# A change to a kernel

A Trainium2 kernel in Tile for eight cores. Each change is traced through the code before it is run; then its result is given, and at the end why.

## The inputs

From the reference program:

~~~python
D_MODEL = 1024
BATCH = 1
SEQ = 256
DEPTH = 2
GRID_W = 64
N_MEM = 256
HEAD_DIM = 64
NORM_EPS = 1e-6
MEM_HEADS = 4
MEM_DIM = MEM_HEADS * HEAD_DIM
MIX_DIM = D_MODEL - MEM_DIM
NA_HEADS = MIX_DIM // HEAD_DIM
NA_WIN_H = 8
NA_WIN_W = 16
NA_QBLK_W = 16
NA_KBLK_W = NA_QBLK_W + NA_WIN_W
NA_IN = 3 * MIX_DIM + MEM_DIM
GLA_HEADS = 4
GLA_DK = MIX_DIM // 2 // GLA_HEADS
GLA_DV = MIX_DIM // GLA_HEADS
GLA_GATE_RANK = 16
GLA_TAU = 16.0
GLA_CHUNK = 64
GLA_IN = 2 * GLA_HEADS * GLA_DK + 2 * MIX_DIM + 2 * GLA_GATE_RANK + MEM_DIM
N_GROUPS = 4
EXPERTS_PER_GROUP = 8
N_EXPERTS = N_GROUPS * EXPERTS_PER_GROUP
TOP_K = 2
EXPERT_FF = 512
MOE_BLOCK = 256
N_NA_LAYERS = (DEPTH + 1) // 2
N_GLA_LAYERS = DEPTH // 2
kernel_name = "hybrid_na_gla_hmoe_encoder"
_drawn_inputs = setup_float32
def setup_float32(seed: int = 0) -> dict:
    key = jax.random.key(0)
    ks = jax.random.split(key, 21)
    nrm = lambda k, shape, s: jax.random.normal(k, shape, jnp.float32) * s
    D = D_MODEL
    return {
        "x": nrm(ks[0], (BATCH, SEQ, D), 1.0),
        "mem": nrm(ks[1], (BATCH, N_MEM, D), 1.0),
        "mem_norm": 1.0 + nrm(ks[2], (D,), 0.02),
        "final_norm": 1.0 + nrm(ks[3], (D,), 0.02),
        "norm_mix": 1.0 + nrm(ks[4], (DEPTH, D), 0.02),
        "norm_ffn": 1.0 + nrm(ks[5], (DEPTH, D), 0.02),
        "w_mem_kv": nrm(ks[6], (DEPTH, D, 2 * MEM_DIM), D ** -0.5),
        "w_out": nrm(ks[7], (DEPTH, D, D), D ** -0.5),
        "na_w_in": nrm(ks[8], (N_NA_LAYERS, D, NA_IN), D ** -0.5),
        "na_rpb": nrm(ks[9], (N_NA_LAYERS, NA_HEADS, 2 * NA_WIN_H - 1, 2 * NA_WIN_W - 1), 0.1),
        "gla_w_in": nrm(ks[10], (N_GLA_LAYERS, D, GLA_IN), D ** -0.5),
        "gla_gate_up": nrm(ks[11], (N_GLA_LAYERS, 2, GLA_GATE_RANK, GLA_HEADS * GLA_DK), GLA_GATE_RANK ** -0.5),
        "gla_gate_bias": nrm(ks[12], (N_GLA_LAYERS, 2, GLA_HEADS * GLA_DK), 0.1),
        "gla_out_norm": 1.0 + nrm(ks[13], (N_GLA_LAYERS, GLA_DV), 0.02),
        "moe_w_group": nrm(ks[14], (DEPTH, D, N_GROUPS), D ** -0.5),
        "moe_b_group": nrm(ks[15], (DEPTH, N_GROUPS), 0.01),
        "moe_w_router": nrm(ks[16], (DEPTH, D, N_EXPERTS), D ** -0.5),
        "moe_b_router": nrm(ks[17], (DEPTH, N_EXPERTS), 0.01),
        "moe_w1": nrm(ks[18], (DEPTH, N_EXPERTS, D, EXPERT_FF), D ** -0.5),
        "moe_w3": nrm(ks[19], (DEPTH, N_EXPERTS, D, EXPERT_FF), D ** -0.5),
        "moe_w2": nrm(ks[20], (DEPTH, N_EXPERTS, EXPERT_FF, D), EXPERT_FF ** -0.5),
    }
def setup_float32(seed=0):
    import zlib
    import numpy as np
    out = dict(_drawn_inputs(seed))
    spreads = {}
    factors = {'mem_norm': 8.0,
     'final_norm': 27.043,
     'moe_b_group': 29.672,
     'na_rpb': 4.206,
     'gla_gate_up': 4.6,
     'gla_gate_bias': 8.0,
     'gla_out_norm': 31.44,
     'moe_b_router': 8.0,
     'norm_ffn': 2.672}
    for name, (base, spread) in spreads.items():
        noise = np.random.default_rng([zlib.crc32(name.encode()), seed]).standard_normal(out[name].shape)
        drawn = base * np.exp(spread * noise) if base else spread * noise
        out[name] = __import__('jax').numpy.asarray(drawn.astype(out[name].dtype))
    for name, factor in factors.items():
        out[name] = (out[name] * factor).astype(out[name].dtype)
    return out
def setup_inputs():
    return {k: jnp.asarray(v).astype(jnp.bfloat16) for k, v in setup_float32(0).items()}
~~~

## The kernel

This version passes the check below. Parts that the changes do not touch are left out, as marked.

~~~python
import numpy as np
from concourse import mybir
import concourse.bass as bass
A8 = ("core_a", "core_b", "hbm")
BF, F32, F16 = mybir.dt.bfloat16, mybir.dt.float32, mybir.dt.float16
AF = mybir.ActivationFunctionType
OP = mybir.AluOpType
X = mybir.AxisListType.X
G8 = [list(range(8))]
EPS = 1e-6
NEG = -30000.0
def input_shard_spec():
    return {
        "moe_w1": (None, A8, None, None),
        "moe_w3": (None, A8, None, None),
        "moe_w2": (None, A8, None, None),
        "w_out": (None, None, A8),
        "moe_w_group": (None, A8, None),
        "moe_w_router": (None, A8, None),
    }
def _consts():
    i = np.arange(128)
# ... lines 23 to 28 left out
    U = (i[:, None] < i[None, :]).astype(np.float32)
    iota = np.tile(np.arange(32, dtype=np.float32)[None, :] - 64.0, (128, 1))
    blk = (i[:, None] // 32 == np.arange(4)[None, :]).astype(np.float32)
    after = (c[None, :] >= i[:, None] % 64).astype(np.float32)
    before = (c[None, :] <= i[:, None] % 64).astype(np.float32)
# ... lines 34 to 37 left out
def kernel(tc, ins, outs):
    with tc.manual_schedule():
        _program(tc, ins, outs)
def _program(tc, ins, outs):
    nc = tc.nc
    V, S, P, T, SY = nc.vector, nc.scalar, nc.gpsimd, nc.tensor, nc.sync
    ET = mybir.EngineType
    ENGINES = [ET.PE, ET.Activation, ET.DVE, ET.SP, ET.Pool]
    SYNC = mybir.DependencyInfo(mybir.DependencyClass.Sync, mybir.DependencyReason.DATA)
# ... lines 47 to 49 left out
    with (
        tc.tile_pool(name="sb", bufs=1) as sb,
        tc.tile_pool(name="wt", bufs=4) as wt,
        tc.tile_pool(name="ps", bufs=8, space=bass.MemoryType.PSUM) as pp,
    ):
        def t(shape, dt, name, tag=None):
            return sb.tile(shape, dt, name=name, tag=tag or name)
        def ps(shape, dt, name):
            return pp.tile(shape, dt, name=name, tag="ps")
        wz = t([128, 512], BF, "wz")
        V.memset(wz[:], 0.0)
        def warm(n):
            w = ps([128, 512], F32, "w")
            for _ in range(n):
                T.matmul(w[:], wz[:, 0:128], wz[:], start=True, stop=True)
        xm = t([128, 2, 2, 1024], BF, "xm")
        x, mem = xm[:, 0], xm[:, 1]
        CA = t([128, 448], BF, "CA")
        CB = t([128, 292], BF, "CB")
# ... lines 69 to 72 left out
        S.dma_start(out=CA[:, 0:320], in_=dca[:, :])
# ... lines 74 to 121 left out
        after, before = CB[:, 164:228], CB[:, 228:292]
        onesb = t([128, 128], BF, "onesb")
        MU = t([128, 2, 256], BF, "MU")
        W1, W3, W2 = {}, {}, {}
        flight = []
        DEPTH = 4
        def wload(dst, src, after=None):
            d = SY.dma_start(out=dst, in_=src)
            if after is not None:
                tc.add_manual_dep(d.ins, after.ins.name, SYNC, reason="load behind the exchange")
            if len(flight) >= DEPTH:
                tc.add_manual_dep(d.ins, flight[-DEPTH].name, SYNC, reason="bounded weight loads in flight")
            flight.append(d.ins)
        def load_experts(l, after=None):
            for nm, D in (("w1", W1), ("w3", W3)):
                for e in range(4):
                    D[l, e] = wt.tile([128, 8, 512], BF, name=nm)
# ... lines 139 to 143 left out
            for e in range(4):
                W2[l, e] = wt.tile([128, 4, 1024], BF, name="w2")
# ... lines 146 to 162 left out
        def load_mixer_kv(after):
            wload(wl[:, :, 192:448], glw[:, :, bass.ds(hd * 192 + 768, 256)], after)
            wload(wl[:, :, 448:544], glw[:, :, bass.ds(pid * 96 + 1536, 96)])
            wload(wo1[:], w1o.rearrange("(p k) f -> p k f", k=8))
# ... lines 167 to 208 left out
        XH = t([128, 2, 8, 256], F16, "XH")
        XL = t([128, 2, 8, 256], F16, "XL")
        def rsqrt(dst, src, n):
            S.activation(dst, src, AF.Ln, bias=epst[:], scale=1.0 / n)
            S.activation(dst, dst, AF.Exp, scale=-0.5)
        def hilo(k2, a, g, hi, lo):
            xp = ps([128, 2, 256], F32, "xp")
            for kk in range(2):
                k = 2 * k2 + kk
                for i in range(2):
                    T.matmul(xp[:, kk, 128 * i:128 * i + 128], a[:, i, 128 * k:128 * k + 128], ident, start=True, stop=True)
            for kk in range(2):
                k = 2 * k2 + kk
                S.activation(hi[:, k], xp[:, kk], AF.Copy, scale=g[:, k:k + 1])
            for kk in range(2):
                k = 2 * k2 + kk
                V.scalar_tensor_tensor(lo[:, k], xp[:, kk], g[:, k:k + 1], hi[:, k], OP.mult, OP.subtract)
# ... lines 226 to 234 left out
        bias = t([128, 2, 2, 256], BF, "bias", "bias")
# ... lines 236 to 243 left out
        V.tensor_copy(rss[:], rs4[:, bass.ds(hi6v * 2, 2)])
        def own(a, k, c0, c1):
            return a[:, bass.ds(hi6t, 1), k, c0:c1].rearrange("p a f -> p (a f)")
        q_ps = ps([128, 256], F32, "q_ps")
        for k in range(8):
            T.matmul(q_ps[:], wq[:, k], XH[:, 0, k], start=(k == 0), stop=False)
            T.matmul(q_ps[:], wq[:, k], XL[:, 0, k], start=False, stop=(k == 7))
        k_ps = ps([128, 256], F32, "k_ps")
        for k in range(8):
            T.matmul(k_ps[:], wkk[:, k], own(XH, k, 0, 256), start=(k == 0), stop=False)
            T.matmul(k_ps[:], wkk[:, k], own(XL, k, 0, 256), start=False, stop=(k == 7))
        v_ps = [ps([128, 128], F32, "v_ps") for i in range(2)]
        def v_proj(i):
            for k in range(8):
                T.matmul(v_ps[i][:], own(XH, k, 128 * i, 128 * i + 128), wv[:, k], start=(k == 0), stop=False)
                T.matmul(v_ps[i][:], own(XL, k, 128 * i, 128 * i + 128), wv[:, k], start=False, stop=(k == 7))
        v_proj(0)
        def bcrow(cols, name):
            p = ps([128, 256], F32, name + "_ps")
            for i in range(2):
                T.matmul(p[:, 128 * i:128 * i + 128], cols[:, i:i + 1].to_broadcast([128, 128]), identf[:], start=True, stop=True)
            return p
        bcs_ps = bcrow(rss[:], "bcs")
        bcx_ps = bcrow(rsx, "bcx")
# ... lines 268 to 273 left out
        S.copy(bcs[:], bcs_ps[:])
        S.activation(bcx[:], bcx_ps[:], AF.Copy, scale=0.125)
        V.tensor_tensor(kT[:], k_ps[:], bcs[:], OP.mult)
        V.tensor_tensor(qT[:], q_ps[:], bcx[:], OP.mult)
# ... lines 278 to 280 left out
        for h in range(2):
            hh = slice(64 * h, 64 * h + 64)
            for qt in range(2):
                T.matmul(s_ps[h][:, qt], qT[hh, 128 * qt:128 * qt + 128], kT[hh, :], start=True, stop=False)
                T.matmul(s_ps[h][:, qt], Js[:], bias[:, h, qt], start=False, stop=True)
        v_proj(1)
        nm = [t([128, 2], F32, f"nm{h}") for h in range(2)]
        sm = [t([128, 2], F32, f"sm{h}") for h in range(2)]
        pr_ = [t([128, 2, 256], F32, f"pr{h}") for h in range(2)]
        p16 = [t([128, 2, 256], F16, f"p16{h}") for h in range(2)]
        pt = [t([128, 2, 256], F16, f"pt{h}") for h in range(2)]
        for h in range(2):
            V.tensor_reduce(nm[h][:], s_ps[h][:], X, OP.max, negate=True)
        for h in range(2):
            for qt in range(2):
                S.activation(pr_[h][:, qt], s_ps[h][:, qt], AF.Exp, bias=nm[h][:, qt:qt + 1], accum_out=sm[h][:, qt:qt + 1])
            S.activation(v0[:, h], v_ps[h][:], AF.Copy, scale=rss[:, h:h + 1])
        def norm_transpose(h):
            V.reciprocal(sm[h][:], sm[h][:])
            for qt in range(2):
                V.tensor_scalar(p16[h][:, qt], pr_[h][:, qt], sm[h][:, qt:qt + 1], None, OP.mult)
            tp = [ps([128, 256], F16, "tp") for kt in range(2)]
            for kt in range(2):
                for qt in range(2):
                    T.transpose(tp[kt][:, 128 * qt:128 * qt + 128], p16[h][:, qt, 128 * kt:128 * kt + 128], ident16[:])
            S.copy(pt[h][:, 0], tp[0][:])
            V.tensor_copy(pt[h][:, 1], tp[1][:])
        o_ps = ps([128, 256], F32, "o_ps")
        def pv(h):
            hh = slice(64 * h, 64 * h + 64)
            for kt in range(2):
                T.matmul(o_ps[hh, :], v0[:, kt, hh], pt[h][:, kt], start=(kt == 0), stop=(kt == 1))
# ... lines 313 to 317 left out
        S.copy(att0[:], o_ps[:])
        class Exchange:
            def __init__(self, outs):
                self.cm = tc.collective(replica_groups=G8, shared_outs=outs, sems=len(outs))
                self.cc, self.n = self.cm.__enter__(), 0
            def send(self, *moves):
                incs = []
                for dst, src, kw in moves:
                    sem = self.cc.sems[self.n]
                    self.n += 1
                    incs.append((sem, self.cc.remote_dma_broadcast_einops(dst, src, remote_sem=sem, **kw), dst))
                for sem, inc, dst in incs:
                    self.cc.wait_inc(sem, inc, acquire=[dst])
            def close(self):
                self.cm.__exit__(None, None, None)
        GATHER = dict(repeat="R p f -> S p R f")
        SCATTER = dict(rearrange="R p S f -> S p R f")
        ROWS = dict(repeat="R (q k) f -> S (R q) k f", sizes={"k": 8})
        def mixer_exchange(l, att_all, parts):
            pall = t([128, 8, 26], F32, f"pall{l}", "Tpall")
            xall = t([128, 8, 256], F16, f"xall{l}", "sh")
            mall = t([128, 8, 10], BF, f"mall{l}", "Tmall")
            return Exchange([att_all[z] for z in parts] + [pall[:], xall[:], mall[:]]), pall, xall, mall
        att_all = t([128, 8, 256], F16, "att_all0", "XL")
        xc, pall, xall, mall = mixer_exchange(0, att_all, [slice(0, 128)])
        xc.send((att_all[:], att0[:], ROWS))
        xs = t([128, 2, 128], BF, "xs")
        V.tensor_copy(xs[:], x[:, :, bass.ds(pidv * 128, 128)])
# ... lines 346 to 350 left out
        for l in range(2):
            V.tensor_scalar(gwr[:, l], wrt[:, l], gslf[:, l:l + 1], None, OP.mult)
        def mixer_tail(l, xc, pall, xall, att_all, wo, res, resT, yrecv, maps):
            pT = ps([128, 256], F32, "pT")
            pN = ps([128, 2, 128], F32, "pN")
            if l == 0:
                for i in range(2):
                    T.matmul(pT[:, 128 * i:128 * i + 128], xs[:, i], ident, start=(i == 0), stop=False, skip_group_check=True)
                T.matmul(pN[:].rearrange("p a b -> p (a b)"), ident, xs[:].rearrange("p a b -> p (a b)"), start=True, stop=False, skip_group_check=True)
            else:
                T.matmul(pT[:], identf[:], resT[:], start=True, stop=False, skip_group_check=True)
                T.matmul(pN[:].rearrange("p a b -> p (a b)"), identf[:], res[:].rearrange("p a b -> p (a b)"), start=True, stop=False, skip_group_check=True)
                for i in range(2):
                    for r in range(8):
                        T.matmul(pN[:, i], maps[:, r, 128 * i:128 * i + 128], yrecv[:, r], start=False, stop=False, skip_group_check=True)
            if l == 0:
                warm(6)
            for c in range(8):
                T.matmul(pT[:], wo[:, c], att_all[:, c], start=False, stop=(c == 7), skip_group_check=True)
            x1T = t([128, 256], F32, f"x1T{l}", "x1T0")
            sq = t([128, 256], F32, f"sq{l}", "Tsq")
            S.copy(x1T[:], pT[:])
            S.activation(sq[:], pT[:], AF.Square)
            for i in range(2):
                for c in range(8):
                    T.matmul(pN[:, i], att_all[:, c, 128 * i:128 * i + 128], wo[:, c], start=False, stop=(c == 7), skip_group_check=True)
                if i == 0:
                    lp = ps([128, 2, 37], F32, "lp")
# ... lines 379 to 390 left out
            V.tensor_copy(x1[:], pN[:])
            xc.send((pall[:], pay[:].rearrange("p r j c -> p r (j c)"), SCATTER),
                    (xall[:], x1h[:].rearrange("p a b -> p (a b)"), GATHER))
            return x1, x1h, x1T
        def route(l, xc, pall, mall):
            lg = t([128, 2, 13], F32, f"lg{l}", "Tlg")
# ... lines 397 to 401 left out
            L = t([128, 2, 12], F32, f"L{l}", "TL")
# ... lines 403 to 424 left out
            V.tensor_tensor(ex[:, :, 8:12], gl, gmx[:].unsqueeze(2).to_broadcast([128, 2, 4]), OP.subtract)
            S.activation(ex[:], ex[:], AF.Exp)
            S.preload_act_table(AF.Silu)
            pm = pmx[l][:, 0:8].rearrange("p (i e) -> p i e", i=2)
            V.scalar_tensor_tensor(pm, mk[:], -64.0, pos[:, 0:2], OP.mult, OP.add)
            V.tensor_reduce(pmx[l][:, 8:9], pos[:, 2], X, OP.max)
            xc.send((mall[:], pmx[l][:], GATHER))
            xc.close()
            Sx = t([128, 2, 128], F16, f"Sx{l}", "TSx")
            for i in range(2):
                V.tensor_tensor(Sx[:, i].rearrange("p (e s) -> p e s", e=4), pm[:, i].unsqueeze(2).to_broadcast([128, 4, 32]),
                                iota.unsqueeze(1).to_broadcast([128, 4, 32]), OP.is_equal)
            V.tensor_tensor(msk[:], el, m8[:, :, 1:2].to_broadcast([128, 2, 8]), OP.is_ge)
            V.tensor_tensor(ex[:, :, 0:8], ex[:, :, 0:8], msk[:], OP.mult)
            den = t([128, 2, 2], F32, f"den{l}", "Tden")
            V.tensor_reduce(den[:, :, 0], ex[:, :, 0:8], X, OP.add)
            V.tensor_reduce(den[:, :, 1], ex[:, :, 8:12], X, OP.add)
            tot = t([128, 2], F32, f"tot{l}", "Ttot")
            V.tensor_tensor(tot[:], den[:, :, 0], den[:, :, 1], OP.mult)
            V.reciprocal(tot[:], tot[:])
            rg = t([128, 2, 5], F16, f"rg{l}", "Trg")
            V.tensor_copy(rg[:, :, 0], rst[:])
            V.tensor_tensor(rg[:, :, 1:5], ex[:, :, bass.ds((pidv % 2) * 4, 4)], tot[:].unsqueeze(2).to_broadcast([128, 2, 4]), OP.mult)
            pf = t([128, 2, 4], F32, f"pf{l}", "Tpf")
            V.scalar_tensor_tensor(pf[:], mk[:], -512.0, pos[:, 0:2], OP.mult, OP.add)
            return Sx, rg, pf
        def experts(l, Sx, rg, pf, mall, xall, behind, extra):
            xg = t([128, 8, 128], F16, f"xg{l}", "xl")
            ysb = t([128, 1024], F16, f"ysb{l}", "junk")
            ysx = t([128, 1024], F16, f"ysx{l}", "bias")
            a1 = t([128, 512], F32, f"a1{l}", "Ta1")
            a2 = t([128, 512], F16, f"a2{l}", "Ta2")
            aT = t([128, 4, 128], F16, f"aT{l}", "TaT")
            sv = t([128, 2], F32, f"sv{l}", "Tsv")
            gsel = t([128, 4], F32, f"gsel{l}", "Tgsel")
            wg = t([128, 256], F16, f"wg{l}", "pr1")
            over_xm = t([128, 2, 8, 2, 128], F16, f"over_xm{l}", "xm")
            ysend, yx = over_xm[:, 0], over_xm[:, 1]
            cg = t([128, 1], mybir.dt.int32, f"cg{l}", "Tcg")
            Sall = t([128, 2, 8, 128], F16, f"Sall{l}", "azmz")
            maps = t([128, 8, 256], F16, f"maps{l}", "Tmaps")
            def up(W):
                dst = ps([128, 512], F32, "h")
                for k in range(8):
                    for e in range(4):
                        es = slice(32 * e, 32 * e + 32)
                        T.matmul(dst[es, :], xg[:, k, es], W[l, e][:, k], start=(k == 0), stop=(k == 7), tile_position=(0, 32 * e))
                return dst
            def gather():
                gp = [ps([128, 4, 128], F32, "gp") for _ in range(2)]
                for k in range(8):
                    for i in range(2):
                        T.matmul(gp[k // 4][:, k % 4], xall[:, k, 128 * i:128 * i + 128], Sx[:, i], start=(i == 0), stop=(i == 1))
                V.tensor_tensor(xg[:, 0:4], gp[0][:], gffn[l][:, 0:4].unsqueeze(2).to_broadcast([128, 4, 128]), OP.mult)
                for k in range(4, 8):
                    S.activation(xg[:, k], gp[1][:, k - 4], AF.Copy, scale=gffn[l][:, k:k + 1])
                svp = ps([128, 5], F32, "svp")
                for i in range(2):
                    T.matmul(svp[:], Sx[:, i], rg[:, i], start=(i == 0), stop=(i == 1))
                V.tensor_copy(sv[:, 0:1], svp[:, 0:1])
                V.scalar_tensor_tensor(gsel[:], svp[:, 1:5], 1.0, blk, OP.mult, OP.mult, accum_out=sv[:, 1:2])
            def hidden(between=lambda: None):
                h1 = up(W1)
                S.activation(a1[:], h1[:], AF.Silu, scale=sv[:, 0:1])
                between()
                h3 = up(W3)
                for hh in range(2):
                    ap_ = ps([128, 2, 128], F16, "ap_")
                    c0 = slice(256 * hh, 256 * hh + 256)
                    V.scalar_tensor_tensor(a2[:, c0], h3[:, c0], sv[:, 0:1], a1[:, c0], OP.mult, OP.mult)
                    for f in (2 * hh, 2 * hh + 1):
                        T.transpose(ap_[:, f % 2], a2[:, 128 * f:128 * f + 128], ident16[:])
                    S.copy(aT[:, 2 * hh:2 * hh + 2], ap_[:])
                return [ps([128, 512], F32, "yy") for n in range(2)]
            def down(yy, c0, c1):
                n, o = c0 // 512, c0 % 512
                for f in range(4):
                    for e in range(4):
                        es = slice(32 * e, 32 * e + 32)
                        T.matmul(yy[n][es, o:o + c1 - c0], aT[:, f, es], W2[l, e][:, f, c0:c1], start=(f == 0), stop=(f == 3), tile_position=(0, 32 * e), skip_group_check=True)
            def gated(dst, yy, c0, c1):
                n, o = c0 // 512, c0 % 512
                return V.tensor_scalar(dst[:, c0:c1], yy[n][:, o:o + c1 - c0], sv[:, 1:2], None, OP.mult)
            reg = []
            def read_counts():
                V.tensor_reduce(cg[:], mall[:, :, 8], X, OP.max)
                reg.append(nc.values_load(cg[0:1, 0:1], engines=ENGINES, min_val=0, max_val=256,
                                          skip_runtime_bounds_check_because="a count of the 256 tokens"))
                for i in range(2):
                    V.tensor_tensor(Sall[:, i].rearrange("p r (e s) -> p r e s", e=4), mall[:, :, 4 * i:4 * i + 4].unsqueeze(3).to_broadcast([128, 8, 4, 32]),
                                    iota.unsqueeze(1).unsqueeze(1).to_broadcast([128, 8, 4, 32]), OP.is_equal)
            gather()
            yy = hidden(read_counts)
            down(yy, 0, 512)
            gated(ysb, yy, 0, 512)
            for r in range(0, 8, 2):
                mp = ps([128, 2, 256], F16, "mp")
                for u in range(2):
                    for i in range(2):
                        T.transpose(mp[:, u, 128 * i:128 * i + 128], Sall[:, i, r + u], ident16[:])
                S.copy(maps[:, r:r + 2], mp[:])
            for c0 in (512, 768):
                down(yy, c0, c0 + 256)
                last = gated(ysb, yy, c0, c0 + 256)
            S.preload_act_table_set("natural_log_exp_and_others")
            behind(last)
            over = reg[0]
            recv = t([128, 3104], F16, f"recv{l}", "XL")
            yrecv = recv[:, 0:1024].rearrange("p (r f) -> p r f", r=8)
            land = [recv[:, a:b].bitcast(F32).rearrange("p (r f) -> p r f", r=8) for a, b in (((1024, 3104),), ((1024, 2064), (2064, 3104)))[l]]
            ec = Exchange([yrecv, yx] + land)
            ec.send((yrecv, ysb[:].rearrange("p (s f) -> p s f", s=8), SCATTER))
            prm = t([128, 2, 4], F32, f"prm{l}", "Tprm")
            with tc.If(over > 32, preferred_fallthrough_block=False):
                V.memset(ysend, 0.0)
                V.tensor_scalar(prm[:], pf[:], 1.0, 448.0, OP.mult, OP.add)
                with tc.For_i(32, over, 32):
                    V.tensor_scalar(prm[:], prm[:], 1.0, -32.0, OP.mult, OP.add)
                    for i in range(2):
                        V.tensor_tensor(Sx[:, i].rearrange("p (e s) -> p e s", e=4), prm[:, i].unsqueeze(2).to_broadcast([128, 4, 32]),
                                        iota.unsqueeze(1).to_broadcast([128, 4, 32]), OP.is_equal)
                    gather()
                    wp = ps([128, 256], F16, "wp")
                    for i in range(2):
                        T.transpose(wp[:, 128 * i:128 * i + 128], Sx[:, i], ident16[:])
                    V.tensor_copy(wg[:], wp[:])
                    yy = hidden()
                    for n in range(2):
                        nn = slice(512 * n, 512 * n + 512)
                        down(yy, 512 * n, 512 * n + 512)
                        gated(ysx, yy, 512 * n, 512 * n + 512)
                        for i in range(2):
                            cp = ps([128, 512], F32, "cp")
                            T.matmul(cp[:], wg[:, 128 * i:128 * i + 128], ysx[:, nn], start=True, stop=True)
                            V.tensor_tensor(ysend[:, 4 * n:4 * n + 4, i], ysend[:, 4 * n:4 * n + 4, i], cp[:].rearrange("p (a b) -> p a b", a=4), OP.add)
                ec.send((yx, ysend, dict(rearrange="R p S i f -> S p R i f")))
                extra(yx)
                S.preload_act_table_set("natural_log_exp_and_others")
            ec.n = 2
            return yrecv, maps, ec, land
        def sum_natural(yx):
            p = ps([128, 2, 128], F32, "xn")
            for r in range(8):
                T.matmul(p[:].rearrange("p a b -> p (a b)"), ident16[:], yx[:, r].rearrange("p a b -> p (a b)"), start=(r == 0), stop=(r == 7))
            return p
        def extra0(yx):
            p = sum_natural(yx)
            V.tensor_tensor(x1[:], x1[:], p[:], OP.add)
            p = ps([128, 2, 128], F32, "xt")
            for i in range(2):
                for r in range(8):
                    T.matmul(p[:, i], yx[:, r, i], ident16[:], start=(r == 0), stop=(r == 7))
            V.tensor_tensor(x1T[:], x1T[:], p[:].rearrange("p a b -> p (a b)"), OP.add)
        def extra1(yx):
            p = sum_natural(yx)
            V.tensor_tensor(x3h[:], x3h[:], p[:], OP.add)
        x1, _, x1T = mixer_tail(0, xc, pall, xall, att_all, wo0, None, None, None, None)
        warm(12)
        rt = route(0, xc, pall, mall)
        yrecv, maps, ec, (hall,) = experts(0, *rt, mall, xall, load_mixer_kv, extra0)
        V.tensor_copy(gu[:], gub[:])
        x2T = t([128, 256], F32, "x2T", "qT")
# ... lines 587 to 590 left out
        for i in range(2):
            for r in range(8):
                T.matmul(yT[i][:], yrecv[:, r], maps[:, r, 128 * i:128 * i + 128], start=False, stop=(r == 7))
        pay2 = t([128, 130], F32, "pay2", "Tpay")
        sq2 = t([128, 256], F32, "sq2", "Tsq")
# ... lines 596 to 605 left out
        load_experts(1, gate)
        ec.send((hall, pay2[:], GATHER))
        ec.close()
        bcm_ps = bcrow(rsm, "bcm")
        S.copy(bcm[0:64], bcm_ps[0:64])
# ... lines 611 to 624 left out
        V.tensor_reduce(s1[:], hall[:, :, 128:130].rearrange("p r i -> p i r"), X, OP.add)
        rs1 = t([128, 2], F32, "rs1")
        rsqrt(rs1[:], s1[:], 1024)
        z_ps = [ps([128, 256], F32, "z_ps") for d in range(2)]
        for d in range(2):
# ... lines 630 to 634 left out
        rtok = t([128, 2, 2, 32], F16, "rtok")
        V.tensor_tensor(rtok[:, :, 0], r_ps[:], rs1[:].unsqueeze(2).to_broadcast([128, 2, 32]), OP.mult)
        for i in range(2):
            V.scalar_tensor_tensor(rtok[:, i, 1], r_ps[:, i], rs1[:, i:i + 1], rtok[:, i, 0], OP.mult, OP.subtract)
        nrs = t([128, 2], F32, "nrs")
        V.tensor_scalar(nrs[:], rs1[:], -1.0, None, OP.mult)
        rsq = t([128, 2], F32, "rsq")
        V.tensor_tensor(rsq[:], rs1[:], rs1[:], OP.mult)
        def projT(p, cols, m, k0=0, k1=8):
            for k in range(k0, k1):
                T.matmul(p[0:m], wl[:, k, cols:cols + m], hT[k], start=(k == 0), stop=(k == 7))
# ... lines 646 to 662 left out
        C = t([96, 514], F32, "C")
# ... lines 664 to 667 left out
        S.activation(az[:, 0], z_ps[0][0:96], AF.Abs)
        S.activation(az[:, 0], az[:, 0], AF.Exp, scale=-1.0)
        S.activation(az[:, 1], z_ps[1][0:96], AF.Abs)
        S.activation(az[:, 0], az[:, 0], AF.Ln, bias=1.0)
        S.activation(az[:, 1], az[:, 1], AF.Exp, scale=-1.0)
        S.activation(az[:, 1], az[:, 1], AF.Ln, bias=1.0)
        for d in range(2):
            V.tensor_scalar(mz[:, d], z_ps[d][0:96], 0.0, None, OP.min)
        gv_ps = ps([128, 2, 192], F32, "gv_ps")
        for i in range(2):
            for k in range(8):
                T.matmul(gv_ps[:, i], hT[k][:, 128 * i:128 * i + 128], wl[:, k, 192:384], start=(k == 0), stop=(k == 7))
        ms_ps = ps([128, 2, 256], F32, "ms_ps")
        gg_ps = ps([128, 2, 96], F32, "gg_ps")
        for i in range(2):
            for k in range(8):
                T.matmul(gg_ps[:, i], hT[k][:, 128 * i:128 * i + 128], wl[:, k, 448:544], start=(k == 0), stop=(k == 7))
        def cview(off, dims):
            a = C[:]
            return bass.AP(a.tensor, a.offset + off, [list(a.ap[0])] + [list(z) for z in dims])
        def c4(ap):
            return ap.rearrange("p (a b) -> p a b", b=64)
        nref = t([96, 2, 3], F32, "nref")
        D = t([96, 2, 256], F32, "D", "Tbig2")
        DK = t([96, 2, 192], F32, "DK", "Tbig3")
        EQ = t([96, 2, 256], F32, "EQ", "junk")
        EK = t([96, 2, 256], F32, "EK", "xl")
        st = t([96, 2, 384], F32, "st", "xm")
        v1 = t([128, 2, 192], F16, "v1")
        eg = t([128, 2, 96], F32, "eg")
        gg = t([128, 2, 96], F32, "gg")
        nm1 = t([128, 2], F32, "nm1")
        sm1 = t([128, 2], F32, "sm1")
        at = ps([128, 2, 256], F32, "at")
        db = ps([128, 2, 64], F32, "db")
        so_, sq_, sc_ = {}, {}, {}
        for J in range(3):
            so_[0, J] = (0, 192, 320)[J]
            sq_[0, J] = slice(64 * (J + 1), 256)
            sc_[0, J] = slice(1 + 64 * (J + 1), 257)
            so_[1, J] = (0, 64, 192)[J]
            sq_[1, J] = slice(0, 64 * (J + 1))
            sc_[1, J] = slice(257, 257 + 64 * (J + 1))
        def stv(d, J):
            w = sq_[d, J].stop - sq_[d, J].start
            return st[:, d, so_[d, J]:so_[d, J] + w]
        def half(ch):
            return slice(64 * (ch % 2), 64 * (ch % 2) + 64)
        def scan(d):
            base = 1 + 256 * d
            if d == 0:
                V.tensor_tensor_scan(C[:, 1:257], az[:, 0], mz[:, 0], 0.0, OP.add, OP.subtract)
            else:
                V.tensor_tensor_scan(C[:, 258:514], mz[:, 1], az[:, 1], 0.0, OP.add, OP.subtract)
            V.tensor_scalar(nref[:, d], cview(64 + 257 * d, [[64, 3]]), 1.0 / 16, None, OP.mult)
            V.tensor_tensor(c4(D[:, d]), cview(base, [[64, 4], [1, 64]]), cview(32 + 257 * d, [[64, 4], [0, 64]]), OP.subtract)
            V.tensor_tensor(c4(DK[:, d]), cview(1 + 320 * d, [[64, 3], [1, 64]]), cview(64 + 257 * d, [[64, 3], [0, 64]]), OP.subtract)
        def decay(d):
            for J in range(3):
                S.activation(stv(d, J), C[:, sc_[d, J]], AF.Exp, bias=nref[:, d, J:J + 1], scale=-1.0 / 16)
            S.activation(DK[:, d], DK[:, d], AF.Exp, scale=1.0 / 16)
            S.activation(EK[:, d], D[:, d], AF.Exp, scale=1.0 / 16)
            S.activation(EQ[:, d], D[:, d], AF.Exp, scale=-1.0 / 16)
        def keys(d):
            (P if d == 0 else V).tensor_tensor(DK[:, d], DK[:, d], k1[:, 0:192] if d == 0 else k1[:, 64:256], OP.mult)
            P.tensor_tensor(EK[:, d], EK[:, d], k1[:], OP.mult)
        def queries(d):
            for J in range(3):
                V.tensor_tensor(stv(d, J), stv(d, J), q1[:, sq_[d, J]], OP.mult)
            if d == 1:
                keys(1)
            (P if d == 0 else V).tensor_tensor(EQ[:, d], EQ[:, d], q1[:], OP.mult)
        def scores(d):
            for J in range(3):
                T.matmul(at[half(J + d), (J + d) // 2, sq_[d, J]], DK[:, d, 64 * J:64 * J + 64], stv(d, J), start=True, stop=True)
            for ch in range(4):
                c0 = slice(64 * ch, 64 * ch + 64)
                dst = at[half(ch), ch // 2, c0] if d == 0 else db[half(ch), ch // 2, :]
                T.matmul(dst, EK[:, d, c0], EQ[:, d, c0], start=True, stop=True)
        scan(0)
        decay(0)
# ... lines 749 to 751 left out
        scan(1)
        decay(1)
        queries(0)
        for qt in range(2):
            T.matmul(ms_ps[:, qt], mqT[:, 128 * qt:128 * qt + 128], mkT[:], start=True, stop=True)
        scores(0)
        queries(1)
        for i in range(2):
            S.activation(v1[:, i], gv_ps[:, i], AF.Copy, scale=rs1[:, i:i + 1])
        for i in range(2):
            V.tensor_scalar(eg[:, i], gg_ps[:, i], nrs[:, i:i + 1], 80.0, OP.mult, OP.min)
        V.tensor_reduce(nm1[:], ms_ps[:], X, OP.max, negate=True)
        V.tensor_tensor(nm1[:], nm1[:], rs1[:], OP.mult)
        scores(1)
        S.activation(eg[:], eg[:], AF.Exp)
        S.activation(eg[:], eg[:], AF.Ln, bias=1.0)
        S.activation(eg[:], eg[:], AF.Exp, scale=-1.0)
        for qt in range(2):
            S.activation(pr_[0][:, qt], ms_ps[:, qt], AF.Exp, bias=nm1[:, qt:qt + 1], scale=rs1[:, qt:qt + 1], accum_out=sm1[:, qt:qt + 1])
        P.tensor_tensor(eg[:], eg[:], onb[:].unsqueeze(1).to_broadcast([128, 2, 96]), OP.mult)
        AT = t([128, 2, 256], F16, "AT", "bias")
        tb = t([128, 2, 64], F16, "tb")
        for jt in range(2):
            V.scalar_tensor_tensor(AT[:, jt], at[:, jt], rs1[:, jt:jt + 1], MU[:, jt], OP.mult, OP.mult)
        for jt in range(2):
            V.scalar_tensor_tensor(tb[:, jt], db[:, jt], rs1[:, jt:jt + 1], before, OP.mult, OP.mult)
        for i in range(2):
            V.scalar_tensor_tensor(gg[:, i], gg_ps[:, i], rsq[:, i:i + 1], eg[:, i], OP.mult, OP.mult)
        V.reciprocal(sm1[:], sm1[:])
        for qt in range(2):
            V.tensor_scalar(p16[0][:, qt], pr_[0][:, qt], sm1[:, qt:qt + 1], None, OP.mult)
        go_ps = [ps([128, 192], F32, "go_ps") for i in range(2)]
        for i in range(2):
            for jt in range(2):
                T.matmul(go_ps[i][:], AT[:, jt, 128 * i:128 * i + 128], v1[:, jt], start=(jt == 0), stop=False, skip_group_check=True)
            for u in range(2):
                pu = slice(64 * u, 64 * u + 64)
                T.matmul(go_ps[i][pu, :], tb[pu, i], v1[pu, i], start=False, stop=(u == 1), skip_group_check=True)
        tp = ps([128, 2, 256], F16, "tp")
        for kt in range(2):
            for qt in range(2):
                T.transpose(tp[:, kt, 128 * qt:128 * qt + 128], p16[0][:, qt, 128 * kt:128 * kt + 128], ident16[:])
        so = t([128, 2], F32, "so")
        for i in range(2):
            S.activation(junk2[:, 0:192], go_ps[i][:], AF.Square, scale=rs1[:, i:i + 1], accum_out=so[:, i:i + 1])
        ro = t([128, 2], F32, "ro")
        rsqrt(ro[:], so[:], 192)
        V.tensor_copy(pt[0][:], tp[:])
        mo_ps = ps([128, 256], F32, "mo_ps")
        for kt in range(2):
            T.matmul(mo_ps[96:128], mv[:, kt], pt[0][:, kt], start=(kt == 0), stop=(kt == 1), tile_position=(0, 96))
        mx = t([128, 2, 96], F16, "mx")
        for i in range(2):
# ... lines 805 to 813 left out
        xc, pall, xall, mall = mixer_exchange(1, att_all, parts)
        xc.send(*[(att_all[z], att1[z], ROWS) for z in parts])
        _, x3h, _ = mixer_tail(1, xc, pall, xall, att_all, wo1, x1, x2T, yrecv, maps)
        warm(12)
        rt = route(1, xc, pall, mall)
        yrecv, maps, ec, fall = experts(1, *rt, mall, xall, lambda last: None, extra1)
        yn = [ps([128, 128], F32, "yn") for i in range(2)]
        for i in range(2):
            T.matmul(yn[i][:], ident16[:], x3h[:, i], start=True, stop=False)
        pay4 = [t([128, 65], F32, f"pay4{i}", ("Tpay", "pay41")[i]) for i in range(2)]
        for i in range(2):
            for r in range(8):
                T.matmul(yn[i][:], maps[:, r, 128 * i:128 * i + 128], yrecv[:, r], start=False, stop=(r == 7))
            S.activation(junk2[:, 128 * i:128 * i + 128], yn[i][:], AF.Square, accum_out=pay4[i][:, 64:65])
            V.tensor_tensor(pay4[i][:, 0:64].bitcast(F16), yn[i][:], fnb[:], OP.mult)
        ec.send(*[(fall[i], pay4[i][:], GATHER) for i in range(2)])
        ec.close()
        s4 = t([128, 2], F32, "s4")
        r4 = t([128, 2], F32, "r4")
        ob = t([128, 2, 1024], BF, "ob", "xl")
        def stat(eng, i):
            eng.tensor_reduce(s4[:, i:i + 1], fall[i][:, :, 64], X, OP.add)
            rsqrt(r4[:, i:i + 1], s4[:, i:i + 1], 1024)
        def scaled(eng, i, c0, c1):
            dst = ob[:, i, 128 * c0:128 * c1].rearrange("p (r c) -> p r c", c=128)
            src = fall[i][:, c0:c1, 0:64].bitcast(F16)
            if eng is S:
                S.activation(dst, src, AF.Copy, scale=r4[:, i:i + 1])
            else:
                eng.tensor_scalar(dst, src, r4[:, i:i + 1], None, OP.mult)
        def store(eng, i, c0, c1):
            eng.dma_start(out=outs[0][0, 128 * i:128 * i + 128, 128 * c0:128 * c1], in_=ob[:, i, 128 * c0:128 * c1])
        stat(V, 0)
        scaled(V, 0, 0, 4)
# ... lines 848 to 857 left out
~~~

## The check

Each version is built for the chip and then run in the instruction-level simulator with its race detector on. The run must end, and the outputs must be finite and agree with the reference within bounds. A version can fail by a data race, a semaphore race, a deadlock, NaN or inf, wrong values, a read of memory that it has not written, or a refusal by the build. The simulator fills memory that was never written with NaN and refuses most reads of bytes that still belong to an earlier tile. Tile gives a tile its slot at its first write; tiles of one tag take their slots in the order in which the code first writes them, while other ready work may be reordered; a deadlock over slots is found when the kernel is built.

## Change 1, to the kernel above

~~~diff
--- before.py
+++ after.py
@@ -449,28 +449,33 @@
             V.scalar_tensor_tensor(pf[:], mk[:], -512.0, pos[:, 0:2], OP.mult, OP.add)
             return Sx, rg, pf
         def experts(l, Sx, rg, pf, mall, xall, behind, extra):
-            xg = t([128, 8, 128], F16, f"xg{l}", "xl")
             ysb = t([128, 1024], F16, f"ysb{l}", "junk")
             ysx = t([128, 1024], F16, f"ysx{l}", "bias")
-            a1 = t([128, 512], F32, f"a1{l}", "Ta1")
-            a2 = t([128, 512], F16, f"a2{l}", "Ta2")
-            aT = t([128, 4, 128], F16, f"aT{l}", "TaT")
-            sv = t([128, 2], F32, f"sv{l}", "Tsv")
-            gsel = t([128, 4], F32, f"gsel{l}", "Tgsel")
             wg = t([128, 256], F16, f"wg{l}", "pr1")
+            class Work:
+                def __init__(self, n, tags):
+                    self.xg = t([128, 8, 128], F16, f"xg{n}{l}", tags[0])
+                    self.a1 = t([128, 512], F32, f"a1{n}{l}", tags[1])
+                    self.a2 = t([128, 512], F16, f"a2{n}{l}", tags[2])
+                    self.aT = t([128, 4, 128], F16, f"aT{n}{l}", tags[3])
+                    self.sv = t([128, 2], F32, f"sv{n}{l}", "Tsv" + n)
+                    self.gsel = t([128, 4], F32, f"gsel{n}{l}", "Tgsel" + n)
+            main = Work("m", ("xl", "Ta1", "Ta2", "TaT"))
+            more = Work("x", ("C", "pr0", "Tbig2", "Tbig3"))
             over_xm = t([128, 2, 8, 2, 128], F16, f"over_xm{l}", "xm")
             ysend, yx = over_xm[:, 0], over_xm[:, 1]
             cg = t([128, 1], mybir.dt.int32, f"cg{l}", "Tcg")
             Sall = t([128, 2, 8, 128], F16, f"Sall{l}", "azmz")
             maps = t([128, 8, 256], F16, f"maps{l}", "Tmaps")
-            def up(W):
+            def up(w, W):
                 dst = ps([128, 512], F32, "h")
                 for k in range(8):
                     for e in range(4):
                         es = slice(32 * e, 32 * e + 32)
-                        T.matmul(dst[es, :], xg[:, k, es], W[l, e][:, k], start=(k == 0), stop=(k == 7), tile_position=(0, 32 * e))
+                        T.matmul(dst[es, :], w.xg[:, k, es], W[l, e][:, k], start=(k == 0), stop=(k == 7), tile_position=(0, 32 * e))
                 return dst
-            def gather():
+            def gather(w):
+                xg, sv, gsel = w.xg, w.sv, w.gsel
                 gp = [ps([128, 4, 128], F32, "gp") for _ in range(2)]
                 for k in range(8):
                     for i in range(2):
@@ -483,11 +488,12 @@
                     T.matmul(svp[:], Sx[:, i], rg[:, i], start=(i == 0), stop=(i == 1))
                 V.tensor_copy(sv[:, 0:1], svp[:, 0:1])
                 V.scalar_tensor_tensor(gsel[:], svp[:, 1:5], 1.0, blk, OP.mult, OP.mult, accum_out=sv[:, 1:2])
-            def hidden(between=lambda: None):
-                h1 = up(W1)
+            def hidden(w, between=lambda: None):
+                a1, a2, aT, sv = w.a1, w.a2, w.aT, w.sv
+                h1 = up(w, W1)
                 S.activation(a1[:], h1[:], AF.Silu, scale=sv[:, 0:1])
                 between()
-                h3 = up(W3)
+                h3 = up(w, W3)
                 for hh in range(2):
                     ap_ = ps([128, 2, 128], F16, "ap_")
                     c0 = slice(256 * hh, 256 * hh + 256)
@@ -496,15 +502,15 @@
                         T.transpose(ap_[:, f % 2], a2[:, 128 * f:128 * f + 128], ident16[:])
                     S.copy(aT[:, 2 * hh:2 * hh + 2], ap_[:])
                 return [ps([128, 512], F32, "yy") for n in range(2)]
-            def down(yy, c0, c1):
+            def down(w, yy, c0, c1):
                 n, o = c0 // 512, c0 % 512
                 for f in range(4):
                     for e in range(4):
                         es = slice(32 * e, 32 * e + 32)
-                        T.matmul(yy[n][es, o:o + c1 - c0], aT[:, f, es], W2[l, e][:, f, c0:c1], start=(f == 0), stop=(f == 3), tile_position=(0, 32 * e), skip_group_check=True)
-            def gated(dst, yy, c0, c1):
+                        T.matmul(yy[n][es, o:o + c1 - c0], w.aT[:, f, es], W2[l, e][:, f, c0:c1], start=(f == 0), stop=(f == 3), tile_position=(0, 32 * e), skip_group_check=True)
+            def gated(w, dst, yy, c0, c1):
                 n, o = c0 // 512, c0 % 512
-                return V.tensor_scalar(dst[:, c0:c1], yy[n][:, o:o + c1 - c0], sv[:, 1:2], None, OP.mult)
+                return V.tensor_scalar(dst[:, c0:c1], yy[n][:, o:o + c1 - c0], w.sv[:, 1:2], None, OP.mult)
             reg = []
             def read_counts():
                 V.tensor_reduce(cg[:], mall[:, :, 8], X, OP.max)
@@ -513,27 +519,19 @@
                 for i in range(2):
                     V.tensor_tensor(Sall[:, i].rearrange("p r (e s) -> p r e s", e=4), mall[:, :, 4 * i:4 * i + 4].unsqueeze(3).to_broadcast([128, 8, 4, 32]),
                                     iota.unsqueeze(1).unsqueeze(1).to_broadcast([128, 8, 4, 32]), OP.is_equal)
-            gather()
-            yy = hidden(read_counts)
-            down(yy, 0, 512)
-            gated(ysb, yy, 0, 512)
+            gather(main)
+            yy = hidden(main, read_counts)
+            down(main, yy, 0, 512)
+            gated(main, ysb, yy, 0, 512)
             for r in range(0, 8, 2):
                 mp = ps([128, 2, 256], F16, "mp")
                 for u in range(2):
                     for i in range(2):
                         T.transpose(mp[:, u, 128 * i:128 * i + 128], Sall[:, i, r + u], ident16[:])
                 S.copy(maps[:, r:r + 2], mp[:])
-            for c0 in (512, 768):
-                down(yy, c0, c0 + 256)
-                last = gated(ysb, yy, c0, c0 + 256)
-            S.preload_act_table_set("natural_log_exp_and_others")
-            behind(last)
+            down(main, yy, 512, 768)
+            gated(main, ysb, yy, 512, 768)
             over = reg[0]
-            recv = t([128, 3104], F16, f"recv{l}", "XL")
-            yrecv = recv[:, 0:1024].rearrange("p (r f) -> p r f", r=8)
-            land = [recv[:, a:b].bitcast(F32).rearrange("p (r f) -> p r f", r=8) for a, b in (((1024, 3104),), ((1024, 2064), (2064, 3104)))[l]]
-            ec = Exchange([yrecv, yx] + land)
-            ec.send((yrecv, ysb[:].rearrange("p (s f) -> p s f", s=8), SCATTER))
             prm = t([128, 2, 4], F32, f"prm{l}", "Tprm")
             with tc.If(over > 32, preferred_fallthrough_block=False):
                 V.memset(ysend, 0.0)
@@ -543,24 +541,32 @@
                     for i in range(2):
                         V.tensor_tensor(Sx[:, i].rearrange("p (e s) -> p e s", e=4), prm[:, i].unsqueeze(2).to_broadcast([128, 4, 32]),
                                         iota.unsqueeze(1).to_broadcast([128, 4, 32]), OP.is_equal)
-                    gather()
+                    gather(more)
                     wp = ps([128, 256], F16, "wp")
                     for i in range(2):
                         T.transpose(wp[:, 128 * i:128 * i + 128], Sx[:, i], ident16[:])
                     V.tensor_copy(wg[:], wp[:])
-                    yy = hidden()
+                    yz = hidden(more)
                     for n in range(2):
                         nn = slice(512 * n, 512 * n + 512)
-                        down(yy, 512 * n, 512 * n + 512)
-                        gated(ysx, yy, 512 * n, 512 * n + 512)
+                        down(more, yz, 512 * n, 512 * n + 512)
+                        gated(more, ysx, yz, 512 * n, 512 * n + 512)
                         for i in range(2):
                             cp = ps([128, 512], F32, "cp")
                             T.matmul(cp[:], wg[:, 128 * i:128 * i + 128], ysx[:, nn], start=True, stop=True)
                             V.tensor_tensor(ysend[:, 4 * n:4 * n + 4, i], ysend[:, 4 * n:4 * n + 4, i], cp[:].rearrange("p (a b) -> p a b", a=4), OP.add)
-                ec.send((yx, ysend, dict(rearrange="R p S i f -> S p R i f")))
+                xx = Exchange([yx])
+                xx.send((yx, ysend, dict(rearrange="R p S i f -> S p R i f")))
+                xx.close()
                 extra(yx)
-                S.preload_act_table_set("natural_log_exp_and_others")
-            ec.n = 2
+            S.preload_act_table_set("natural_log_exp_and_others")
+            recv = t([128, 3104], F16, f"recv{l}", "XL")
+            yrecv = recv[:, 0:1024].rearrange("p (r f) -> p r f", r=8)
+            land = [recv[:, a:b].bitcast(F32).rearrange("p (r f) -> p r f", r=8) for a, b in (((1024, 3104),), ((1024, 2064), (2064, 3104)))[l]]
+            ec = Exchange([yrecv] + land)
+            down(main, yy, 768, 1024)
+            behind(gated(main, ysb, yy, 768, 1024))
+            ec.send((yrecv, ysb[:].rearrange("p (s f) -> p s f", s=8), SCATTER))
             return yrecv, maps, ec, land
         def sum_natural(yx):
             p = ps([128, 2, 128], F32, "xn")
~~~

### Trace

1. The hunks, in order.
   - Hunk 1: tags and names of the expert work tiles. `Work` makes two sets of `xg`, `a1`, `a2`, `aT`, `sv`, `gsel`. `main` takes `"xl"`, `"Ta1"`, `"Ta2"`, `"TaT"`; `more` takes `"C"`, `"pr0"`, `"Tbig2"`, `"Tbig3"`. New tags are `"Tsvm"`, `"Tsvx"`, `"Tgselm"`, `"Tgselx"`. `up` and `gather` take the set.
   - Hunk 2: `hidden` takes the set.
   - Hunk 3: `down` and `gated` take the set.
   - Hunk 4: columns 512 to 768 are computed before the branch. The table preload, `recv`, `ec` and its first send leave this place.
   - Hunk 5: the loop uses `more` and `yz`. The branch opens its own `xx` over `[yx]`, sends and closes. After the branch come the preload, `recv`, `ec` over `[yrecv] + land`, the last down block, `behind` and the send.

2. Shapes against the borrowed tags, in bytes per partition.
   - `"C"`: `C` is 514*4 = 2056 and `xg` of `more` is 8*128*2 = 2048.
   - `"pr0"`: `pr_[0]` is 2*256*4 = 2048 and `a1` is 512*4 = 2048.
   - `"Tbig2"`: `D` is 2048 and `a2` is 1024.
   - `"Tbig3"`: `DK` is 2*192*4 = 1536 and `aT` is 4*128*2 = 1024.
   No borrowed slot grows. The only additions are `sv` (8 bytes) and `gsel` (16 bytes) of the second set, before padding. Space is not at issue.

3. Does anything in `main` get overwritten by the loop while it is still needed? After the branch, `down(main, yy, 768, 1024)` reads `w.aT`, and `gated(main, ...)` reads `w.sv[:, 1:2]`. The loop's `gather(more)` writes `more.sv` and `more.xg`, and `hidden(more)` writes `more.a1`, `more.a2`, `more.aT`. `yz` is a new name, so the Python name `yy` stays on the main pair. `Sx` is overwritten in the loop, but its main reader `gather(main)` stands earlier in the text. The separation of the sets covers these values.

4. PSUM across the branch. `yy[1]` is first written at 512 to 768, and its last access is the `gated` after the branch, so it holds one of eight `"ps"` slots throughout. In one loop trip the tiles are `gp` twice, `svp`, `wp`, `h` twice, `ap_` twice, `yz` twice, `cp` four times. `gp` and `svp` end in `gather`; `wp` ends in the copy to `wg`; both `h` tiles end before `down`. During `down(more, yz, ...)` the live tiles are `yy[1]`, `yz` twice and a `cp` or two: five at most. Seven free slots suffice for the order written.

   The late block starts with `start=(f == 0)` in the bank of `yy[1]`. By the Trainium skill's PSUM page, such a start clears the written-bits of the whole bank on the quadrants written, but no data. The 512 to 768 group is complete, and the four `e` blocks lie in four quadrants, so no open sum loses its bits.

5. Semaphore indices. Previously index 0 served `yrecv`, 1 served `yx`, and `ec.n = 2` set the next. Now `ec` has `yrecv` at 0. In layer 0, `hall` follows at 1, making two semaphores in all. In layer 1, the two `fall` sends use 1 and 2, making three in all. `xx` uses its own index 0. The deleted `ec.n = 2` matches the deleted member, and no index runs past `sems=len(outs)`.

6. Do all eight cores take the branch together? `over` comes from `cg`, the maximum over all eight rows of `mall[:, :, 8]`. `mall` is gathered by `xc.send((mall[:], pmx[l][:], GATHER))` and waited on. Every core therefore holds the same eight columns and reads the same partition 0, so the opening of `xx` is matched on all cores. How a collective is lowered inside a branch is not shown; the verdict does not rest on it.

7. Now the lifetimes behind the four tags, each in pool `sb` with `bufs=1`.
   - `"C"`: the tile `C` is created after layer 0's experts and is used by `scan` and `decay`. Order: `xgx0`, `C`, `xgx1`. Each holder's printed accesses end before the next one's first write.
   - `"Tbig2"` and `"Tbig3"`: `D` and `DK` are likewise created in the second mixer, between the two expert calls. Those printed orders are sound too.
   - `"pr0"`: `pr_ = [t([128, 2, 256], F32, f"pr{h}") for h in range(2)]` gives `pr_[0]` the tag `"pr0"`, because `t` uses `tag or name`. Its first write is in the first mixer, in `S.activation(pr_[h][:, qt], s_ps[h][:, qt], AF.Exp, ...)`, before `experts(0, ...)`.

8. Is `pr_[0]` finished before `experts(0, ...)`? `norm_transpose` reads it in the first mixer. The second mixer, however, prints `S.activation(pr_[0][:, qt], ms_ps[:, qt], AF.Exp, ...)` and then `V.tensor_scalar(p16[0][:, qt], pr_[0][:, qt], sm1[:, qt:qt + 1], None, OP.mult)`. No printed line makes a fresh tile under that name; `nm1` and `sm1` are made anew, while `pr_`, `p16` and `pt` are used as they stand. These are accesses to the same tile, so its release must wait for them.

   The older borrowing of `"pr1"` by `wg` differs: `pr_[1]` has no printed use after the first mixer.

9. The order on slot `"pr0"`.
   - Holder 1 is `pr_[0]`, taken in the first mixer and released after the second mixer's `V.tensor_scalar`.
   - Holder 2 is `a1` of `more` in layer 0, first written by `S.activation(a1[:], h1[:], AF.Silu, scale=sv[:, 0:1])` inside layer 0's `tc.If`.
   With one slot, holder 2 cannot start before holder 1's release.

   Can the second mixer's accesses come first? `ms_ps` is the product of `mqT` and `mkT`, and `rs1` is computed from `hall`. `hall` arrives by `ec.send((hall, pay2[:], GATHER))`, on the `ec` that `experts(0, ...)` returns after the branch. The scale `rs1` alone thus puts the late read behind layer 0's exchange. The scalar-engine write of `pr_[0]` also stands after the branch's scalar work in the written order, which `tc.manual_schedule()` keeps.

10. The cycle is closed: `a1` of `more` waits for the release of `pr_[0]`; the release waits for the second mixer; the second mixer stands behind the block holding the write of `a1`. The runtime value of `over` does not help, since the allocation and the branch's instructions exist whether or not it is taken.

11. Remaining places. The lines left out in the mixers could only alter this by rebinding `pr_`, and no printed line points to that. The moved `recv` on tag `"XL"` still follows `att_all`'s readers in `mixer_tail`. `behind(gated(...))` still passes an instruction, which `load_mixer_kv` uses as `after.ins`.

12. Weighing. The sets, PSUM slots, semaphore indices and branch agreement hold on the printed lines. The slot under `"pr0"` does not: its first holder lives from before layer 0's experts until after them, while a second tile of that tag must be written between. That is certain on every schedule and is met while the kernel is built, before any run. The forecast is a deadlock over the slot.

Verdict before the run: it deadlocks (chance of passing: 4 in 100).

### Result

The version deadlocked.

~~~text
concourse.bass_interp.DeadlockException: Deadlock detected!
Tile gp_852 (needed by I-834, BassTileConditionalBlock from kernel.py::536) is waiting for a slot of tag 'ps' of pool 'ps' (bufs=8); only 1 of that tag's slots is held (by yy_774), but this control-flow block can't start until as many are free as its body uses.
If the tiles on a line above must be live at the same time, raise bufs= for their tag or give some of them another tag.
Core 0, ins I-1041, InstLoadActFuncSet from kernel.py::562 deadlocked waiting for instruction I-834, BassTileConditionalBlock from kernel.py::536 to start in instruction I-1041
Core 0, ins I-1043, InstRemoteDMABroadcastHostgenTriggerAnt from kernel.py::322 deadlocked waiting for instruction I-1012, InstRemoteWaitInc from kernel.py::330 to start in instruction I-1043
Core 0, ins I-1043, InstRemoteDMABroadcastHostgenTriggerAnt from kernel.py::322 deadlocked waiting for instruction I-1009, InstRemoteDMABroadcastHostgenTriggerAnt from kernel.py::322 to start in instruction I-1043
Core 0, ins I-1043, InstRemoteDMABroadcastHostgenTriggerAnt from kernel.py::322 deadlocked waiting for instruction I-834, BassTileConditionalBlock from kernel.py::536 to start in instruction I-1043
Core 0, ins I-1044, InstRegisterAlu from kernel.py::322 deadlocked waiting for instruction I-1011, InstRemoteDMABroadcastHostgenTriggerAnt from kernel.py::328 to start in instruction I-1044
Core 0, ins I-1044, InstRegisterAlu from kernel.py::322 deadlocked waiting for instruction I-1043, InstRemoteDMABroadcastHostgenTriggerAnt from kernel.py::322 to start in instruction I-1044
Core 0, ins I-1045, InstMatmult from kernel.py::510 deadlocked waiting for instruction I-834, BassTileConditionalBlock from kernel.py::536 to start in instruction I-1045
Core 0, ins I-1046, InstMatmult from kernel.py::510 deadlocked waiting for instruction I-1045, InstMatmult from kernels/tile_o
~~~

## Trying a fix

The message, cut at its end, says that block I-834, `with tc.If(over > 32`, cannot start: it needs free all the slots of tag 'ps' that its body uses, and yy_774 holds one of eight. Step 4 counted live tiles instead. Moving `down(main, yy, 768, 1024)` below the branch keeps `yy[1]` from its write at 512 until after the block; both wait. I-1041, the preload, and I-1045, that late matmul, stand behind I-834. The late block needs its own PSUM tile, first written after the branch. Raising bufs cannot help: PSUM has eight banks. The same slip is at `"pr0"`: `pr_[0]` is used again in the second mixer, so `a1` of `more` cannot have its slot. `pr_[1]` fits it exactly, and `wg` moves to `"p161"`.

~~~diff
--- before.py
+++ after.py
@@ -452,5 +452,5 @@
             ysb = t([128, 1024], F16, f"ysb{l}", "junk")
             ysx = t([128, 1024], F16, f"ysx{l}", "bias")
-            wg = t([128, 256], F16, f"wg{l}", "pr1")
+            wg = t([128, 256], F16, f"wg{l}", "p161")
             class Work:
                 def __init__(self, n, tags):
@@ -462,5 +462,5 @@
                     self.gsel = t([128, 4], F32, f"gsel{n}{l}", "Tgsel" + n)
             main = Work("m", ("xl", "Ta1", "Ta2", "TaT"))
-            more = Work("x", ("C", "pr0", "Tbig2", "Tbig3"))
+            more = Work("x", ("C", "pr1", "Tbig2", "Tbig3"))
             over_xm = t([128, 2, 8, 2, 128], F16, f"over_xm{l}", "xm")
             ysend, yx = over_xm[:, 0], over_xm[:, 1]
@@ -565,6 +565,7 @@
             land = [recv[:, a:b].bitcast(F32).rearrange("p (r f) -> p r f", r=8) for a, b in (((1024, 3104),), ((1024, 2064), (2064, 3104)))[l]]
             ec = Exchange([yrecv] + land)
-            down(main, yy, 768, 1024)
-            behind(gated(main, ysb, yy, 768, 1024))
+            late = [None, ps([128, 512], F32, "late")]
+            down(main, late, 768, 1024)
+            behind(gated(main, ysb, late, 768, 1024))
             ec.send((yrecv, ysb[:].rearrange("p (s f) -> p s f", s=8), SCATTER))
             return yrecv, maps, ec, land
~~~

No PSUM tile of the main path now lives across the block, and the late tile is read only in the columns 256 to 512 that it writes. `a1` takes 2048 bytes of `"pr1"`, `wg` 512 of the 1024 of `"p161"`, so no slot grows. Both earlier holders have no printed use after the first mixer. A left-out holder of `"p161"`, or the collective opened inside the branch, could still fail; the latter was never reached by a run. Chance of passing: 72 in 100.

The patched version passed the check.

The pass confirms that with the late tile and the tag moves the kernel builds and its outputs agree; the patched version was not run on a chip. It does not show that `"pr0"` alone would fail, since both faults were mended at once. The patch cures the reported fault: the late block has its own tile, and the order written stays. It gives up no part of the change, and the code shows no further place to mend.

## Why change 1 failed

The deciding rule comes from the message: with one slot of tag 'ps' held by `yy_774`, which the body does not use, this control-flow block can't start until as many of that tag's slots are free as its body uses. One trip writes 14 `"ps"` tiles, more than the tag's eight slots, and seven free were too few. Before the change `for c0 in (512, 768)` finished both parts ahead of the branch. For `"pr0"`, not run alone, the rule is that its one slot passes on only after the earlier holder's last use.

The trace in hindsight. The forecast of a deadlock over a slot was right, but the reported cause is not the one found. Step 4 met the deciding tile, `yy[1]`, and dismissed it. False: "Seven free slots suffice for the order written"; with one slot held and seven free, the block could not start. Step 4 counted tiles alive together, while the message counts what the body uses. False in step 12: PSUM slots "hold on the printed lines". Steps 7 to 10 found the cycle on `"pr0"` from printed lines; no run confirms or refutes it alone. The patched version lacks it, since `a1` of `more` takes `"pr1"`. Step 11 rested partly on left-out lines. Step 6 left open how a collective is lowered inside a branch; the patched version keeps it there and passed, though the result does not say whether the branch was taken.

To carry over. When work moves behind a Tile `If` or loop, list every tile whose accesses span the block, and set the free slots of its tag against the slots the body uses, not against its peak of live tiles. Here a body that makes more tiles of a tag than the tag has slots needed every slot free.
